# A change to a kernel

A Trainium2 kernel in raw Bass for eight cores. Each change is traced through the code before it is run; then its result is given, and at the end why.

## The inputs

From the reference program:

~~~python
D_MODEL = 2048
BATCH = 8
SEQ = 2048
DEPTH = 1
HEAD_DIM = 128
N_ATTN_HEADS = 12
N_MLSTM_HEADS = 4
ATTN_WIDTH = N_ATTN_HEADS * HEAD_DIM
MLSTM_WIDTH = N_MLSTM_HEADS * HEAD_DIM
MIX_WIDTH = ATTN_WIDTH + MLSTM_WIDTH
WINDOWS = (128, 512, 2048)
DILATIONS = (1, 4, 16)
PAD_MULT = max(WINDOWS)
ROPE_THETA = 10000.0
MLSTM_CHUNK = 128
MLSTM_CONV = 4
D_FF = 5632
FFN_CONV = 3
EPS = 1e-6
IN_WIDTH = 3 * ATTN_WIDTH + 4 * MLSTM_WIDTH + 2 * N_MLSTM_HEADS
IN_SPLITS = (ATTN_WIDTH, 2 * ATTN_WIDTH, 3 * ATTN_WIDTH,
             3 * ATTN_WIDTH + MLSTM_WIDTH, 3 * ATTN_WIDTH + 2 * MLSTM_WIDTH,
             3 * ATTN_WIDTH + 3 * MLSTM_WIDTH, 3 * ATTN_WIDTH + 4 * MLSTM_WIDTH,
             3 * ATTN_WIDTH + 4 * MLSTM_WIDTH + N_MLSTM_HEADS)
kernel_name = 'hymba_mlstm_dilated_attn_convffn'
def setup_inputs(seed: int = 0) -> dict:
    key = jax.random.key(seed)
    ks = jax.random.split(key, 17)
    f32 = jnp.float32
    nrm = jax.random.normal
    x = nrm(ks[0], (BATCH, SEQ, D_MODEL), f32)
    norm_mix_g = 1.0 + 0.02 * nrm(ks[1], (DEPTH, D_MODEL), f32)
    w_in = nrm(ks[2], (DEPTH, D_MODEL, IN_WIDTH), f32) * D_MODEL ** -0.5
    q_norm_g = 1.0 + 0.02 * nrm(ks[3], (DEPTH, HEAD_DIM), f32)
    k_norm_g = 1.0 + 0.02 * nrm(ks[4], (DEPTH, HEAD_DIM), f32)
    mlstm_conv_w = nrm(ks[5], (DEPTH, MLSTM_CONV, 2 * MLSTM_WIDTH), f32) * MLSTM_CONV ** -0.5
    mlstm_conv_b = 0.02 * nrm(ks[6], (DEPTH, 2 * MLSTM_WIDTH), f32)
    b_igate = 0.1 * nrm(ks[7], (DEPTH, N_MLSTM_HEADS), f32)
    b_fgate = jnp.linspace(3.0, 6.0, N_MLSTM_HEADS, dtype=f32)[None, :] + 0.1 * nrm(ks[8], (DEPTH, N_MLSTM_HEADS), f32)
    mlstm_norm_g = 1.0 + 0.02 * nrm(ks[9], (DEPTH, MLSTM_WIDTH), f32)
    w_out = nrm(ks[10], (DEPTH, MIX_WIDTH, D_MODEL), f32) * MIX_WIDTH ** -0.5
    norm_ffn_g = 1.0 + 0.02 * nrm(ks[11], (DEPTH, D_MODEL), f32)
    w_up = nrm(ks[12], (DEPTH, D_MODEL, 2 * D_FF), f32) * D_MODEL ** -0.5
    ffn_conv_w = nrm(ks[13], (DEPTH, FFN_CONV, 2 * D_FF), f32) * FFN_CONV ** -0.5
    ffn_conv_b = 0.02 * nrm(ks[14], (DEPTH, 2 * D_FF), f32)
    w_down = nrm(ks[15], (DEPTH, D_FF, D_MODEL), f32) * D_FF ** -0.5
    return {'x': x, 'norm_mix_g': norm_mix_g, 'w_in': w_in, 'q_norm_g': q_norm_g, 'k_norm_g': k_norm_g,
            'mlstm_conv_w': mlstm_conv_w, 'mlstm_conv_b': mlstm_conv_b, 'b_igate': b_igate, 'b_fgate': b_fgate,
            'mlstm_norm_g': mlstm_norm_g, 'w_out': w_out, 'norm_ffn_g': norm_ffn_g, 'w_up': w_up,
            'ffn_conv_w': ffn_conv_w, 'ffn_conv_b': ffn_conv_b, 'w_down': w_down}
~~~

## The kernel

This version passes the check below. Parts that the changes do not touch are left out, as marked.

~~~python
import numpy as np
import concourse.bass as bass
import concourse.mybir as mybir
from concourse.bass_utils import run_bass_kernel_spmd
F32 = mybir.dt.float32
BF16 = mybir.dt.bfloat16
AF = mybir.ActivationFunctionType
ALU = mybir.AluOpType
S = 2048
D = 2048
P = 128
KC = 16
TT = 512
NT = 4
NHA = 12
NHM = 4
DFF = 5632
NFC = 44
# ... lines 19 to 26 stand in the diff
CF_QG = CF_G2 + 16
CF_KG = CF_QG + 1
CF_MCW = CF_KG + 1
CF_MCB = CF_MCW + 32
# ... lines 31 to 34 left out
NCF = CF_FCB + 88
TA = 256
NTA = S // TA
NST = 19
LAG = 7
NPT = 8
NCH = 16
HS = 1024
# ... lines 43 to 55 stand in the diff
    _T = _t // 2
    _w = [("v", _T, 2 * (_t % 2)), ("v", _T, 2 * (_t % 2) + 1)]
    if _t % 2:
        _w += [("og", _T, 0), ("og", _T, 1)]
    elif _T:
        _w += [("og", _T - 1, 2), ("og", _T - 1, 3)]
    SEQ1 += _w[:1] + ([("ss", _t + 1)] if _t < 7 else []) + ([("sq", _t + 2)] if _t < 6 else []) + _w[1:]
SEQ1 += [("og", 3, 2), ("og", 3, 3)]
GI = {ev: n for n, ev in enumerate([ev for ev in SEQ1 if ev[0] in ("v", "og")])}
NIT = NCH + 4
def fillers(it):
    k = it + 2
    return range(48 * k // NIT, 48 * (k + 1) // NIT)
# ... lines 69 to 74 stand in the diff
    w_qk = nc.dram_tensor("w_qk", [16 * P, KC * 256], F32, kind="ExternalInput").ap()
    w_v = nc.dram_tensor("w_v", [5 * P, KC * 512], F32, kind="ExternalInput").ap()
    w_g = nc.dram_tensor("w_g", [P, KC * 8], F32, kind="ExternalInput").ap()
    w_out = nc.dram_tensor("w_out", [D, D], F32, kind="ExternalInput").ap()
    w_up = nc.dram_tensor("w_up", [D, 2 * DFF], F32, kind="ExternalInput").ap()
    w_down = nc.dram_tensor("w_down", [DFF, D], F32, kind="ExternalInput").ap()
    cbd = nc.dram_tensor("cb", [P, NCB], F32, kind="ExternalInput").ap()
    cfd = nc.dram_tensor("cf", [P, NCF], F32, kind="ExternalInput").ap()
    csd = nc.dram_tensor("cs", [P, 2 * S], F32, kind="ExternalInput").ap()
    outT = nc.dram_tensor("outT", [D, S], F32, kind="ExternalOutput").ap()
    mixd = nc.dram_tensor("mixd", [D, S], BF16, kind="Internal").ap()
    x1d = nc.dram_tensor("x1d", [D, S], F32, kind="Internal").ap()
# ... lines 87 to 90 left out
    x_res = xsl.rearrange("(a p) (k t) -> p k a t", p=P, t=TA)
    mixd_v = mixd.rearrange("(kc p) t -> p kc t", p=P)
# ... lines 93 to 95 left out
    cb = nc.alloc_sbuf_tensor("cbs", [P, NCB], BF16)
    cf = nc.alloc_sbuf_tensor("cfs", [P, NCF], F32)
    wg = nc.alloc_sbuf_tensor("wg", [P, KC, 8], BF16)
    arena = nc.alloc_sbuf_tensor("arena", [P, ARENA_B // 2], BF16)
    def aview(boff, nelem, dt):
        nb = nelem * (4 if dt == F32 else 2)
        assert boff % 4 == 0 and boff + nb <= ARENA_B, (boff, nb)
        a = arena[:, boff // 2:(boff + nb) // 2]
        return a.bitcast(F32) if dt == F32 else a
    def b1view(boff, nelem, dt):
        nb = nelem * (4 if dt == F32 else 2)
        assert boff + nb <= 65536
        a = big1[:, boff // 2:(boff + nb) // 2]
        return a.bitcast(F32) if dt == F32 else a
    def bc_ap(base, dims):
        return bass.AP(base.tensor, base.offset, [list(base.ap[0])] + [list(d) for d in dims])
    ps = [nc.alloc_psum_tensor("ps%d" % i, [P, 512], F32) for i in range(8)]
    psb = [ps[i].bitcast(BF16) for i in range(8)]
    ident = cb[:, CB_ID:CB_ID + 128]
# ... lines 115 to 124 stand in the diff
    def w16(i):
        return wbuf[:, 8192 * i:8192 * (i + 1)]
    def cols512(i):
# ... lines 128 to 146 left out
    def r4(off, dt=F32):
# ... lines 148 to 173 left out
    sc_rs = [aview(16384 + i * 8192 + 2048, TT, F32) for i in range(2)]
    sc_t1 = [aview(16384 + i * 8192 + 4096, TT, F32) for i in range(2)]
    sc_t2 = [aview(16384 + i * 8192 + 6144, TT, F32) for i in range(2)]
    qTb = [aview(32768 + i * 4096, S, BF16) for i in range(2)]
    kTb = [aview(40960 + i * 4096, S, BF16) for i in range(2)]
    vbase = [49152, 65536]
    Vb = [[aview(vbase[i] + l * 4096, S, BF16).rearrange("p (b d) -> p b d", d=128) for l in range(3)]
          for i in range(2)]
    ptb = [aview(77824 + i * 1024, TT, BF16) for i in range(NPT)]
# ... lines 183 to 201 stand in the diff
    d_w = [sem("d_w%d" % i) for i in range(2)]
    d_xs = [sem("d_xs%d" % i) for i in range(3)]
    s_asq, s_ass, s_aln, s_ars, s_hT = sem("a_sq"), sem("a_ss"), sem("a_ln"), sem("a_rs"), sem("a_hT")
    s_g1, s_ge = sem("g1"), sem("ge")
    s_xz, s_xev, s_tap, s_cv1, s_hal, s_sl = sem("xz"), sem("xev"), sem("tap"), sem("cv1"), sem("hal"), sem("sl")
    s_gp, s_gt, s_e0, s_e1, s_lf, s_bp, s_ib, s_eb = (sem("gp"), sem("gt"), sem("e0"), sem("e1"), sem("lf"),
                                                      sem("bp"), sem("ib"), sem("eb"))
    s_f, s_fe = sem("f"), sem("fe")
    d_vst = [sem("d_vst%d" % i) for i in range(2)]
    s_dc = sem("dc")
    s_lr, s_p0, s_E, s_sc, s_kt = sem("lr"), sem("p0"), sem("E"), sem("sc"), sem("kt")
    s_dm1, s_dm2, s_st, s_qs, s_wk, s_kw = sem("dm1"), sem("dm2"), sem("st"), sem("qs"), sem("wk"), sem("kw")
    s_kv, s_R, s_cst, s_cbf, s_nS = sem("kv"), sem("R"), sem("cst"), sem("cbf"), sem("nS")
    s_mx, s_dl, s_dn, s_h1, s_hg, s_sqh = sem("mx"), sem("dl"), sem("dn"), sem("h1"), sem("hg"), sem("sqh")
    s_t4, s_l4, s_rsm, s_h2, s_hm = sem("t4"), sem("l4"), sem("rsm"), sem("h2"), sem("hm")
    d_hm = sem("d_hm")
# ... lines 218 to 229 stand in the diff
    d_xr2 = [sem("d_xr2%d" % i) for i in range(2)]
    d_ot = [sem("d_ot%d" % i) for i in range(2)]
    W_MV, W_OG, W_MQK = (2, 16), (0, 16), [(2, 32), (3, 16), (0, 32), (1, 16)]
    W_V = [(2, 48), (0, 48), (2, 64)]
    W_H = [(h % 4, [48, 16, 64, 16][h % 4] + 16 * (h // 4 + 1)) for h in range(NHA)]
# ... lines 235 to 238 left out
    w_need = []
# ... lines 240 to 243 left out
    def slot512(i):
        return cols512(i % 2)
    def slot256(i):
        return w16(i % 2)[:, 0:22 * 256].rearrange("p (k n) -> p k n", n=256)
    def bC(hf, jb):
        return NB_HALF * hf + jb
# ... lines 250 to 255 left out
    def v_item(b):
        return (b // NST,) + VSEQ[b % NST]
# ... lines 258 to 263 left out
    def v_before(h, name, T):
        if name == "b":
            return NST * (h - 2) + VSEQ.index(("b", 3)) + 1
        u = 15 * h + SSEQ.index((name, T)) - 4 - NPT
        if u < 0:
            return 0
# ... lines 270 to 283 stand in the diff
        e.dma_start(out=cb[:], in_=cbd).then_inc(d_cb, 16)
        load16(2, w_v, 0)
        load16(0, w_v, 1)
# ... lines 287 to 308 left out
        for i in range(NBLK):
            sl = d_w[i % 2]
# ... lines 311 to 332 left out
            else:
                jb2, kh = (k - 26) // 2, (k - 26) % 2
                e.dma_start(out=slot256(i),
                            in_=w_down_v[:, kh * 22:(kh + 1) * 22, jb2 * 256:(jb2 + 1) * 256]).then_inc(sl, 16)
    def sp_program(e):
        e.dma_start(out=cf[:], in_=cfd).then_inc(d_cf, 16)
        for tt in range(NTA):
# ... lines 340 to 342 left out
        def v_store(f):
            vb, i = f // 16, f % 16
            c0 = 512 * vb
# ... lines 346 to 362 left out
        def v_load(h):
            c0, V = h * 128, Vb[h % 2]
            if h >= 2:
                e.wait_ge(s_pv, NST * (h - 1))
            e.dma_start(out=V[0], in_=vd.rearrange("(i k) c -> k i c", k=128)[:, :, c0:c0 + 128]).then_inc(d_V[h % 2], 16)
            for T in range(4):
                e.dma_start(out=V[1][:, 4 * T:4 * (T + 1), :],
                            in_=vd[512 * T:512 * (T + 1), c0:c0 + 128].rearrange("(j i) c -> j i c", i=4)).then_inc(d_V[h % 2], 16)
            e.dma_start(out=V[2], in_=vd.rearrange("(j r) c -> j r c", r=16)[:, :, c0:c0 + 128]).then_inc(d_V[h % 2], 16)
# ... lines 372 to 375 left out
        v_load(0)
        v_load(1)
        def out_store(o):
# ... lines 379 to 441 stand in the diff
        for o in range(2):
            e.wait_ge(d_ot[o], 16 * 32)
    def pe_program(e):
        def sum_squares(tt):
            e.wait_ge(s_asq, tt + 1)
            if tt >= 2:
                e.wait_ge(s_aln, tt - 1)
            for kc in range(KC):
                mm = e.matmul(ps[2 + tt % 2][:, 0:TA], ones, sqA[:, kc, :], start=(kc == 0), stop=(kc == KC - 1))
            mm.then_inc(s_ass, 1)
# ... lines 452 to 455 left out
        def m_values(n, T, s):
# ... lines 457 to 461 left out
            sl = cols512(W_MV[0] // 2)
            for kc in range(KC):
                mm = e.matmul(bank[:], hT[:, kc, c * 128:(c + 1) * 128], sl[:, kc, :], start=(kc == 0), stop=(kc == KC - 1))
            mm.then_inc(s_g1, 1)
        def m_qk(n, p, T, i):
# ... lines 467 to 471 left out
            sl = cols256(W_MQK[h][0])
            for kc in range(KC):
                mm = e.matmul(bank[:], sl[:, kc, part * 128:(part + 1) * 128], hT[:, kc, T * TT:(T + 1) * TT],
                              start=(kc == 0), stop=(kc == KC - 1))
            mm.then_inc(s_g1, 1)
        def m_gates(n, T, h):
# ... lines 478 to 480 left out
            for kc in range(KC):
                mm = e.matmul(bank[:], cols512(W_OG[0] // 2)[:, kc, h * 128:(h + 1) * 128], hT[:, kc, T * TT:(T + 1) * TT],
# ... lines 483 to 493 left out
        for c in range(16):
            for kc in range(KC):
                mm = e.matmul(ps[7][:, c * 8:(c + 1) * 8], hT[:, kc, c * 128:(c + 1) * 128], wg[:, kc, :],
# ... lines 497 to 504 left out
        for c in range(16):
            mm = e.matmul(ps[6][:, c * 4:(c + 1) * 4], triu, lf[:, c, :], start=True, stop=True)
        mm.then_inc(s_bp, 1)
        def v_proj(f):
# ... lines 509 to 513 left out
            sl = cols512(W_V[vb][0] // 2)
            for kc in range(KC):
                mm = e.matmul(ps[f % 2][:], hT[:, kc, i * 128:(i + 1) * 128], sl[:, kc, :],
                              start=(kc == 0), stop=(kc == KC - 1))
            mm.then_inc(s_f, 1)
        def chunk_decay(c):
# ... lines 520 to 524 left out
            for h in range(4):
                mm = e.matmul(ps[2][:, h * 128:(h + 1) * 128], lfrep[:, h, :], triu, start=True, stop=True)
# ... lines 527 to 541 left out
        def chunk_state(c):
            st_, qs_, kw_ = st2[c % 2], qs2[c % 2], kw2[c % 2]
            if c < NCH - 1:
# ... lines 545 to 547 left out
                for h in range(4):
                    bk, o = ps[6 + h // 2], (h % 2) * 256
                    e.matmul(bk[:, o:o + 128], kw_[:, h, :], mvt[:, c, h * 128:(h + 1) * 128], start=True, stop=True)
                    mm = e.matmul(bk[:, o + 128:o + 256], kw_[:, h, :], ones, start=True, stop=True)
# ... lines 552 to 556 left out
            for h in range(4):
# ... lines 558 to 563 left out
                mm = e.matmul(ps[5][:, hs], ones, st_[:, hs], start=(c == 0), stop=True)
# ... lines 565 to 592 left out
        def proj_half(h, g, half):
            n, part, tt = 8 * h + g, g // 4, g % 4
# ... lines 595 to 601 left out
            sl = cols256(h % 4)
            for kc in range(8 * half, 8 * half + 8):
                mm = e.matmul(ps[n % 2][:], sl[:, kc, part * 128:(part + 1) * 128], hT[:, kc, tt * TT:(tt + 1) * TT],
# ... lines 605 to 616 left out
        def scores(a):
            h, name, T = s_item(a)
            q, k = qTb[h % 2], kTb[h % 2]
            if a % NST == 0:
                e.wait_ge(s_qk, 8 * (h + 1))
            if a >= 2:
                e.wait_ge(s_ex, a - 1)
            else:
                e.wait_ge(s_nS, NCH)
            bank = ps[4 + a % 2]
            for i in range(1 if col0(name, T) else 0, 4):
# ... lines 628 to 640 stand in the diff
            h, name, T = v_item(b)
            V1, V2, V3 = Vb[h % 2]
            num, den = ps[6], ps[7]
            if b % NST == 0:
                e.wait_ge(d_V[h % 2], 96 * (h // 2 + 1))
# ... lines 646 to 658 stand in the diff
                for i in range(i0, 4):
# ... lines 660 to 681 stand in the diff
                for k in half_slots(16 * h + 2 * g):
                    att_slot(k)
                proj_half(h, g, 1)
                if 8 * h + g > 0:
# ... lines 686 to 719 stand in the diff
                    e.wait_ge(d_w[bU(hf, ub) % 2], w_need[bU(hf, ub)])
                sl = slot512(bU(hf, ub))
                for gv in range(2):
# ... lines 723 to 741 stand in the diff
                        if kh == 0 and jb2 >= 2:
                            e.wait_ge(s_de, L - 7)
                        for k in range(22):
                            mm = e.matmul(bank[:], sl[:, k, jc2 * 128:(jc2 + 1) * 128],
                                          actT[:, kh * 22 + k, t2 * TT:(t2 + 1) * TT],
                                          start=(kh == 0 and k == 0), stop=(kh == 1 and k == 21))
                        if kh == 1:
                            mm.then_inc(s_d, 1)
                    if kh == 0:
                        mm.then_inc(s_dk, 1)
    def act_program(e):
        def square(tt):
            e.wait_ge(d_xs[tt % 3], 16 * (tt // 3 + 1))
# ... lines 755 to 774 left out
        def silu(m):
            p, T, i = m // 16, (m // 4) % 4, m % 4
            h = 2 * p + i // 2
            dst = mq if i % 2 == 0 else mk
# ... lines 779 to 871 left out
        def norm_out(m):
# ... lines 873 to 879 left out
            e.wait_ge(s_ln, m + 1)
            e.activation(out=sc_rs[m % 2], in_=sc_rs[m % 2], func=AF.Exp, scale=-0.5).then_inc(s_rs, 1)
        def scores_out(a):
# ... lines 883 to 886 left out
            if v_before(h, name, T) > 0:
                e.wait_ge(s_pv, v_before(h, name, T))
            if name == "b":
                e.activation(out=p3b[h % 2][:, 512 * T:512 * (T + 1)], in_=ps[4 + a % 2][:], func=AF.Exp).then_inc(s_ex, 1)
            else:
# ... lines 892 to 899 stand in the diff
            if o >= 2:
                e.wait_ge(s_ost, o - 1)
            e.activation(out=recb[o % 2], in_=ps[7][:], func=AF.Ln).then_inc(s_oln, 1)
            e.wait_ge(s_oln, o + 1)
            e.activation(out=recb[o % 2], in_=recb[o % 2], func=AF.Exp, scale=-1.0).then_inc(s_rec, 1)
# ... lines 905 to 912 stand in the diff
                for k in half_slots(16 * h + 2 * g):
                    att_slot(k)
                proj_out(n)
                if n > 0:
# ... lines 917 to 949 stand in the diff
                        if cp < 2:
                            e.wait_ge(s_g, GH + 32)
                        e.activation(out=y[:, 0:2], in_=halo[:, j, :], func=AF.Copy)
                    e.wait_ge(s_ev, u1)
                    if hf == 0:
# ... lines 955 to 965 stand in the diff
            e.wait_ge(d_xs[tt % 3], 16 * (tt // 3 + 1))
            for kc in range(KC):
                v = e.scalar_tensor_tensor(out=hT[:, kc, tt * TA:(tt + 1) * TA], in0=xs[tt % 3][:, kc, :],
                                           scalar=cf[:, CF_G1 + kc:CF_G1 + kc + 1], in1=rsA[tt % 2],
                                           op0=ALU.mult, op1=ALU.mult)
# ... lines 971 to 994 left out
        for tt in range(NTA):
# ... lines 996 to 1098 left out
        def rotate(m):
            i, h, tt = m % 2, m // 8, m % 4
            tsl = slice(tt * TT, (tt + 1) * TT)
            e.wait_ge(s_nm, m + 1)
            e.tensor_tensor(out=sc_t2[i], in0=ps[3][:], in1=sin2[:, tsl], op=ALU.mult).then_inc(s_t2, 1)
            e.tensor_tensor(out=sc_t1[i], in0=sc_qg[i], in1=cos2[:, tsl], op=ALU.mult).then_inc(s_t1, 1)
            e.wait_ge(s_t2, m + 1)
            e.wait_ge(s_t1, m + 1)
            e.tensor_tensor(out=sc_t1[i], in0=sc_t1[i], in1=sc_t2[i], op=ALU.add).then_inc(s_ta, 1)
            e.wait_ge(s_ta, m + 1)
# ... lines 1109 to 1142 stand in the diff
                for k in half_slots(16 * h + 2 * g):
                    att_slot(k)
                if n > 0:
                    rotate(n - 1)
# ... lines 1147 to 1170 stand in the diff
                    if hf == 0:
                        e.memset(y[:, 0:2], 0.0)
# ... lines 1173 to 1181 stand in the diff
                        if k == 0:
                            e.wait_ge(s_c1, ei + 1)
                        e.scalar_tensor_tensor(out=a, in0=y[:, k:k + HS], scalar=cf[:, CF_FCW + j * 3 + k:CF_FCW + j * 3 + k + 1],
# ... lines 1185 to 1191 stand in the diff
                    L = 32 * hf + 4 * jb2 + q4
                    e.wait_ge(s_d, L + 1)
# ... lines 1194 to 1200 stand in the diff
    pe_program(nc.tensor)
    act_program(nc.scalar)
    dve_program(nc.vector)
    return nc
def _consts():
    cbn = np.zeros((P, NCB), np.float32)
    i = np.arange(P)
    cbn[i, CB_ID + i] = 1.0
    cbn[:, CB_ONE:CB_ONE + 128] = 1.0
    for m in range(64):
# ... lines 1211 to 1224 stand in the diff
    cos = np.cos(ang).astype(np.float32)
    sin = np.sin(ang).astype(np.float32)
    cs = np.concatenate([np.concatenate([cos, cos], 0), np.concatenate([sin, sin], 0)], 1)
    return cbn, np.ascontiguousarray(cs)
def _params(inp):
    cfn = np.zeros((P, NCF), np.float32)
# ... lines 1231 to 1250 left out
def kernel(**inputs):
# ... lines 1252 to 1255 left out
    cbn, cs = _consts()
# ... lines 1257 to 1273 left out
~~~

## The check

Each version is built for the chip and then run in the instruction-level simulator with its race detector on. The run must end, and the outputs must be finite and agree with the reference within bounds. A version can fail by a data race, a semaphore race, a deadlock, NaN or inf, wrong values, a read of memory that it has not written, or a refusal by the build. The simulator fills memory that was never written with NaN and refuses most reads of bytes that still belong to an earlier tile.

## Change 1, to the kernel above

~~~diff
--- before.py
+++ after.py
@@ -19,8 +19,8 @@
 INW = 6664
 EPS = 1e-6
 LNSC = float(np.log(128.0 ** -0.5))
-CB_ID, CB_ONE, CB_PSG, CB_MOWN, CB_MPREV, CB_MOWN4, CB_MPREV4, CB_MOWN1 = 0, 128, 256, 384, 896, 1408, 1920, 2432
-NCB = 2944
+CB_ID, CB_ONE, CB_PSG, CB_MOWN, CB_MPREV = 0, 128, 256, 384, 896
+NCB = 1408
 CF_TRIU = 0
 CF_G1 = 128
 CF_G2 = CF_G1 + 16
@@ -43,13 +43,21 @@
 YW = 1026
 XPW = 516
 GH = 32 + 176
-ARENA_B = 106048
+ARENA_B = 109120
 SSEQ = [("b", b) for b in range(4)]
 VSEQ = []
 for _T in range(4):
     _n = ["o1", "p1", "o2"] + (["p2"] if _T else [])
     SSEQ += [(n, _T) for n in _n]
     VSEQ += [(n, _T) for n in ["b"] + _n]
+V_AT = []
+for _v, (_n, _T) in enumerate(VSEQ):
+    if _n == "b":
+        V_AT += [[]]
+    elif _n == "o1":
+        V_AT += [[_v - 1, _v]]
+    else:
+        V_AT += [[_v]]
 V_LAST = [v for v in range(NST) if v == NST - 1 or VSEQ[v + 1][1] != VSEQ[v][1]]
 SEQ1 = [("sq", 0), ("ss", 0), ("sq", 1)]
 for _t in range(8):
@@ -69,6 +77,9 @@
 def half_slots(hg):
     return range(max(0, NST * (hg - 18) // 16), max(0, NST * (hg - 17) // 16))
 SLOTS_IN_PROJ = NST * (16 * NHA - 18) // 16
+OUT_PART = {SLOTS_IN_PROJ + 8: 0, SLOTS_IN_PROJ + 10: 1}
+FIN = [SLOTS_IN_PROJ + d for d in (15, 16, 17, 19, 21, 22, 23, 24, 25, 26, 27, 28)]
+HL = NHA - 1
 def build():
     nc = bass.Bass("TRN2", target_bir_lowering=False)
     xsl = nc.dram_tensor("xsl", [NTA * P, KC * TA], F32, kind="ExternalInput").ap()
@@ -115,10 +126,7 @@
     ones = cb[:, CB_ONE:CB_ONE + 128]
     psgn = cb[:, CB_PSG:CB_PSG + 128]
     mown = cb[:, CB_MOWN:CB_MOWN + 512]
-    mown1 = cb[:, CB_MOWN1:CB_MOWN1 + 512]
     mprev = cb[:, CB_MPREV:CB_MPREV + 512]
-    mown4 = cb[:, CB_MOWN4:CB_MOWN4 + 512]
-    mprev4 = cb[:, CB_MPREV4:CB_MPREV4 + 512]
     triu = cf[:, CF_TRIU:CF_TRIU + 128]
     def w8(i):
         return wbuf[:, 4096 * i:4096 * (i + 1)]
@@ -183,19 +191,27 @@
     p3b = [aview(86016 + i * 4096, S, BF16) for i in range(2)]
     recb = [aview(94208 + i * 2048, TT, F32) for i in range(2)]
     ostb = [aview(98304 + i * 1024, TT, BF16) for i in range(2)]
-    mixh = b1view(0, KC * HS, BF16).rearrange("p (k t) -> p k t", t=HS)
-    h2p = b1view(32768, KC * HS, BF16).rearrange("p (k t) -> p k t", t=HS)
+    numb = [aview(100352 + i * 2048, TT, F32) for i in range(2)]
+    regA, regB = 0, 32768
+    def tokens(off):
+        return b1view(off, KC * HS, BF16).rearrange("p (k t) -> p k t", t=HS)
+    mixh, h2p = [tokens(regA), tokens(regB)], [tokens(regB), tokens(regA)]
     actT = aview(0, NFC * HS, BF16).rearrange("p (c t) -> p c t", t=HS)
     rs2 = aview(90112, HS, F32)
     halo = aview(94208, 176, F32).rearrange("p (j w) -> p j w", w=2)
-    xr = [aview(i * 2048, TT, F32) for i in range(4)]
-    x1t = [aview(8192 + i * 2048, TT, F32) for i in range(2)]
-    sq2 = [aview(12288 + i * 1024, TT, BF16) for i in range(2)]
-    ybuf = [[b1view((si * 2 + gv) * YW * 4, YW, F32) for gv in range(2)] for si in range(2)]
-    ag = b1view(4 * YW * 4, HS, F32)
-    av = b1view(4 * YW * 4 + 4096, HS, F32)
-    xr2 = [b1view(4 * YW * 4 + 8192 + i * 2048, TT, F32) for i in range(2)]
-    otb = [ag[:, 0:TT], av[:, 0:TT]]
+    xr = [[aview(o + i * 2048, TT, F32) for i in range(3)] for o in (0, 95616)]
+    x1t = [[aview(o + 6144 + i * 2048, TT, F32) for i in range(3)] for o in (0, 95616)]
+    sq2 = [[aview(o + i * 1024, TT, BF16) for i in range(2)] for o in (12288, 90112)]
+    def by_half(off, n):
+        return [b1view(o + off, n, F32) for o in (regA, regB)]
+    ybuf = [[[b1view(o + (si * 2 + gv) * YW * 4, YW, F32) for gv in range(2)] for si in range(2)] for o in (regA, regB)]
+    ag, av = by_half(4 * YW * 4, HS), by_half(4 * YW * 4 + 4096, HS)
+    xr2 = [[b1view(o + 4 * YW * 4 + 8192 + i * 2048, TT, F32) for i in range(2)] for o in (regA, regB)]
+    otb = [[ag[hf][:, 0:TT], av[hf][:, 0:TT]] for hf in range(2)]
+    def out_item(i):
+        return 4 * (i // 8) + i % 4, (i // 4) % 2
+    def third(n, o):
+        return (n - o + 2) // 3
     sem = nc.alloc_semaphore
     d_cb, d_cf, d_wg, d_cs = sem("d_cb"), sem("d_cf"), sem("d_wg"), sem("d_cs")
     d_w8 = [sem("d_w8%d" % i) for i in range(4)]
@@ -218,12 +234,13 @@
     s_pj, s_pev, s_nm, s_ln, s_rs = sem("pj"), sem("pev"), sem("nm"), sem("ln"), sem("rs")
     s_t2, s_t1, s_ta, s_qk = sem("t2"), sem("t1"), sem("ta"), sem("qk")
     s_S, s_ex, s_mk, s_pv = sem("S"), sem("ex"), sem("mk"), sem("pv")
-    s_oln, s_rec, s_ost = sem("oln"), sem("rec"), sem("ost")
+    s_oln, s_rec, s_num, s_ost = sem("oln"), sem("rec"), sem("num"), sem("ost")
     d_ost = [sem("d_ost%d" % i) for i in range(2)]
     d_V = [sem("d_V%d" % i) for i in range(2)]
     d_mix = [sem("d_mix%d" % i) for i in range(2)]
-    d_xr = [sem("d_xr%d" % i) for i in range(4)]
-    d_x1 = [sem("d_x1%d" % i) for i in range(2)]
+    d_mixl = [sem("d_mixl%d" % i) for i in range(2)]
+    d_xr = [sem("d_xr%d" % i) for i in range(3)]
+    d_x1 = [sem("d_x1%d" % i) for i in range(3)]
     s_g, s_ev, s_sq, s_ss, s_rl, s_rs2 = sem("g"), sem("ev"), sem("sq"), sem("ss"), sem("rl"), sem("rs2")
     s_id, s_c1, s_cv, s_si, s_mu = sem("id"), sem("c1"), sem("cv"), sem("si"), sem("mu")
     s_dk, s_d, s_de = sem("dk"), sem("d"), sem("de")
@@ -270,14 +287,13 @@
         return NST * (u // 15) + VSEQ.index(SSEQ[u % 15 + 4]) + 1
     def col0(name, T):
         return 128 if name == "p1" and T == 0 else 0
+    def v_steps(k):
+        j = k - LAG
+        if j < 0 or j >= NST * NHA:
+            return []
+        return [(j // NST * NST + v, v in V_LAST) for v in V_AT[j % NST]]
     def by16(t):
-        return t[:].rearrange("p (r j) -> p r j", j=128)
-    def near(t, i):
-        return by16(t)[:, :, 8 * i:8 * (i + 1)]
-    def every4(t, r, T):
-        return by16(t)[:, r::4, 32 * T:32 * (T + 1)]
-    def tile_cols(t):
-        return t[:].rearrange("p (r j) -> p r j", j=32)
+        return t[:].rearrange("p (j r) -> p r j", r=16)
     def pool_program(e):
         def load16(slot, src, blk):
             e.dma_start(out=w8(slot) if src is w_qk else w16(slot // 2), in_=src[blk * P:(blk + 1) * P, :]).then_inc(d_w8[slot], 16)
@@ -379,63 +395,80 @@
             h, T = o // NT, o % NT
             e.wait_ge(s_ost, o + 1)
             e.dma_start(out=mixd[h * 128:(h + 1) * 128, T * TT:(T + 1) * TT], in_=ostb[o % 2]).then_inc(d_ost[o % 2], 16)
-        def mix_load(hf, k0, k1):
-            for t2 in range(2):
-                t0 = hf * HS + t2 * TT
-                e.dma_start(out=mixh[:, k0:k1, t2 * TT:(t2 + 1) * TT], in_=mixd_v[:, k0:k1, t0:t0 + TT]).then_inc(d_mix[t2], 16)
-        for o in range(44):
+        def mix_load(hf, t2, k0, k1, landed):
+            t0 = hf * HS + t2 * TT
+            e.dma_start(out=mixh[hf][:, k0:k1, t2 * TT:(t2 + 1) * TT], in_=mixd_v[:, k0:k1, t0:t0 + TT]).then_inc(landed[t2], 16)
+        def x_load(hf, i):
+            n, (jc, t2) = 32 * hf + i, out_item(i)
+            if i >= 3:
+                e.wait_ge(s_ev, GH * hf + i - 2)
+            a0 = 4 * hf + 2 * t2
+            e.dma_start(out=xr[hf][n % 3].rearrange("p (a t) -> p a t", t=TA), in_=x_res[:, jc, a0:a0 + 2, :]).then_inc(d_xr[n % 3], 16)
+        def x1_store(hf, i):
+            n, (jc, t2) = 32 * hf + i, out_item(i)
+            if i + 2 < 32:
+                x_load(hf, i + 2)
+            e.wait_ge(s_ev, GH * hf + i + 1)
+            t0 = hf * HS + t2 * TT
+            e.dma_start(out=x1d[jc * 128:(jc + 1) * 128, t0:t0 + TT], in_=x1t[hf][n % 3]).then_inc(d_x1[n % 3], 16)
+        for o in range(42):
             out_store(o)
             if o % NT == NT - 1 and o // NT + 2 < NHA:
                 v_load(o // NT + 2)
         e.wait_ge(s_pj, 8 * NHA)
         for o in range(2):
-            e.wait_ge(d_ost[o], 16 * 22)
-        mix_load(0, 12, 16)
-        mix_load(0, 0, 11)
-        for o in range(44, 48):
+            e.wait_ge(d_ost[o], 16 * 21)
+        for t2 in range(2):
+            mix_load(0, t2, 0, HL, d_mix)
+            mix_load(0, t2, 12, 16, d_mix)
+        e.wait_ge(s_qk, 8 * NHA)
+        x_load(0, 0)
+        x_load(0, 1)
+        for o in range(42, 45):
             out_store(o)
-        for o in range(2):
-            e.wait_ge(d_ost[o], 16 * 24)
-        mix_load(0, 11, 12)
+        e.wait_ge(d_ost[0], 16 * 23)
+        mix_load(0, 0, HL, HL + 1, d_mixl)
+        for i in range(3):
+            x1_store(0, i)
+        out_store(45)
+        e.wait_ge(d_ost[1], 16 * 23)
+        mix_load(0, 1, HL, HL + 1, d_mixl)
+        for i in range(3, 7):
+            x1_store(0, i)
+        out_store(46)
+        for i in range(7, 12):
+            x1_store(0, i)
+        out_store(47)
         for hf in range(2):
             hoff = hf * HS
             if hf == 1:
-                e.wait_ge(s_de, 32)
+                x_load(1, 0)
+                x_load(1, 1)
+            for i in range(0 if hf else 12, 32):
+                x1_store(hf, i)
+            for o in range(3):
+                e.wait_ge(d_x1[o], 16 * third(32 * (hf + 1), o))
+            e.wait_ge(s_g, GH * hf + 32)
+            if hf == 0:
+                e.wait_ge(s_g, GH)
                 for o in range(2):
-                    e.wait_ge(d_ot[o], 16 * 16)
-                mix_load(1, 0, 16)
-            def xload(i):
-                jc, t2 = i // 2, i % 2
-                if i >= 4:
-                    e.wait_ge(s_ev, GH * hf + i - 3)
-                e.dma_start(out=xr[i % 4].rearrange("p (a t) -> p a t", t=TA), in_=x_res[:, jc, 4 * hf + 2 * t2:4 * hf + 2 * t2 + 2, :]
-                            ).then_inc(d_xr[i % 4], 16)
-            xload(0)
-            xload(1)
-            for i in range(32):
-                jc, t2 = i // 2, i % 2
-                if i + 2 < 32:
-                    xload(i + 2)
-                e.wait_ge(s_ev, GH * hf + i + 1)
-                e.dma_start(out=x1d[jc * 128:(jc + 1) * 128, hoff + t2 * TT:hoff + (t2 + 1) * TT], in_=x1t[i % 2]
-                            ).then_inc(d_x1[i % 2], 16)
-            for o in range(2):
-                e.wait_ge(d_x1[o], 16 * 16 * (hf + 1))
-            e.wait_ge(s_g, GH * hf + 32)
+                    e.wait_ge(d_ost[o], 16 * 24)
+                for t2 in range(2):
+                    mix_load(1, t2, 0, 16, d_mix)
             for jb2 in range(8):
                 L0 = 32 * hf + 4 * jb2
                 def x1load(q4):
                     jc, t2 = jb2 * 2 + q4 // 2, q4 % 2
                     if L0 + q4 >= 2:
                         e.wait_ge(s_de, L0 + q4 - 1)
-                    e.dma_start(out=xr2[q4 % 2], in_=x1d[jc * 128:(jc + 1) * 128, hoff + t2 * TT:hoff + (t2 + 1) * TT]
+                    e.dma_start(out=xr2[hf][q4 % 2], in_=x1d[jc * 128:(jc + 1) * 128, hoff + t2 * TT:hoff + (t2 + 1) * TT]
                                 ).then_inc(d_xr2[q4 % 2], 16)
                 x1load(0)
                 x1load(1)
                 for q4 in range(4):
                     jc, t2 = jb2 * 2 + q4 // 2, q4 % 2
                     e.wait_ge(s_de, L0 + q4 + 1)
-                    e.dma_start(out=outT[jc * 128:(jc + 1) * 128, hoff + t2 * TT:hoff + (t2 + 1) * TT], in_=otb[q4 % 2]
+                    e.dma_start(out=outT[jc * 128:(jc + 1) * 128, hoff + t2 * TT:hoff + (t2 + 1) * TT], in_=otb[hf][q4 % 2]
                                 ).then_inc(d_ot[q4 % 2], 16)
                     if q4 + 2 < 4:
                         x1load(q4 + 2)
@@ -628,13 +661,13 @@
                 cols = slice(128 * i, 128 * (i + 1))
                 if name == "b":
                     r = 4 * T + i
-                    kk, qq = k[:, r::16], q[:, 128 * r:128 * (r + 1)]
+                    kk, qq = k[:, r::16], q[:, r::16]
                 elif name[1] == "1":
-                    j = 4 * T + i - (name == "p1")
-                    kk, qq = k[:, 128 * j:128 * (j + 1)], near(q, 4 * T + i)
+                    j, t = 4 * T + i - (name == "p1"), 4 * T + i
+                    kk, qq = k[:, 128 * j:128 * (j + 1)], q[:, 128 * t:128 * (t + 1)]
                 else:
                     j = T - (name == "p2")
-                    kk, qq = k[:, 512 * j + i:512 * (j + 1):4], every4(q, i, T)
+                    kk, qq = k[:, 512 * j + i:512 * (j + 1):4], q[:, 512 * T + i:512 * (T + 1):4]
                 mm = e.matmul(bank[:, cols], kk, qq, start=True, stop=True)
             mm.then_inc(s_S, 1)
         def values(b):
@@ -646,13 +679,14 @@
             e.wait_ge(s_mk, s_of(h, name, T))
             first = name == "b"
             if first and (h or T):
-                e.wait_ge(s_ost, NT * h + T)
+                e.wait_ge(s_num, NT * h + T)
+                e.wait_ge(s_oln, NT * h + T)
             if name == "b":
-                p3 = by16(p3b[h % 2])
+                p3 = p3b[h % 2][:].rearrange("p (r j) -> p r j", j=128)
                 for r in range(16):
-                    e.matmul(num[:, 32 * r:32 * (r + 1)], V3[:, r, :], p3[:, r, 32 * T:32 * (T + 1)], start=(r == 0), stop=False,
+                    e.matmul(num[:, r::16], V3[:, r, :], p3[:, r, 32 * T:32 * (T + 1)], start=(r == 0), stop=False,
                              skip_group_check=True)
-                mm = e.matmul(tile_cols(den), ones, p3[:, :, 32 * T:32 * (T + 1)], start=True, stop=False, skip_group_check=True)
+                mm = e.matmul(by16(den), ones, p3[:, :, 32 * T:32 * (T + 1)], start=True, stop=False, skip_group_check=True)
             else:
                 pt = ptb[pt_of(h, name, T)]
                 i0 = 1 if col0(name, T) else 0
@@ -660,22 +694,22 @@
                     p_i = pt[:, 128 * i:128 * (i + 1)]
                     if name[1] == "1":
                         v = V1[:, 4 * T + i - (name == "p1"), :]
-                        o = tile_cols(num)[:, :, 8 * i:8 * (i + 1)]
+                        o = num[:, 128 * i:128 * (i + 1)]
                     else:
                         v = V2[:, 4 * (T - (name == "p2")) + i, :]
-                        o = tile_cols(num)[:, i::4, :]
+                        o = num[:, i::4]
                     e.matmul(o, v, p_i, start=False, stop=False, skip_group_check=True)
                 if name[1] == "1":
-                    o = den[:].rearrange("p (r i j) -> p i r j", i=4, j=8)[:, i0:4, :, :]
+                    o = den[:, 128 * i0:512]
                 else:
-                    o = den[:].rearrange("p (a r j) -> p r a j", r=4, j=32)
+                    o = den[:].rearrange("p (m i) -> p i m", i=4)
                 mm = e.matmul(o, ones, pt[:, 128 * i0:512], start=False, stop=False, skip_group_check=True)
             mm.then_inc(s_pv, 1)
         def att_slot(k):
             if k < NST * NHA:
                 scores(k)
-            if LAG <= k < NST * NHA + LAG:
-                values(k - LAG)
+            for b, last in v_steps(k):
+                values(b)
         for h in range(NHA):
             for g in range(8):
                 proj_half(h, g, 0)
@@ -686,34 +720,54 @@
                     normsum(8 * h + g - 1)
                 for k in half_slots(16 * h + 2 * g + 1):
                     att_slot(k)
+        def out_group(hf, i, blocks):
+            u, (jc, t2) = GH * hf + i, out_item(i)
+            wb = bC(hf, i // 8)
+            if 0 in blocks:
+                if i % 8 == 0:
+                    e.wait_ge(d_w[wb % 2], w_need[wb])
+                if i % 8 == 0 or i == 4:
+                    e.wait_ge(d_mix[t2], [32, 48][hf])
+                if i >= 2:
+                    e.wait_ge(s_ev, u - 1)
+                elif hf == 0:
+                    e.wait_ge(s_pev, 8 * NHA)
+                else:
+                    e.wait_ge(s_de, 28)
+            if hf == 0 and HL in blocks and i % 4 == 0 and i < 8:
+                e.wait_ge(d_mixl[t2], 16)
+            for kc in blocks:
+                mm = e.matmul(ps[u % 2][:], slot512(wb)[:, kc, (jc % 4) * 128:(jc % 4 + 1) * 128],
+                              mixh[hf][:, kc, t2 * TT:(t2 + 1) * TT], start=(kc == 0), stop=(kc == HL), skip_group_check=True)
+            if HL in blocks:
+                mm.then_inc(s_g, 1)
+        OUT_K = [kc for kc in range(KC) if kc != HL]
+        def sumsq(hf, i):
+            t2 = out_item(i)[1]
+            e.wait_ge(s_sq, 32 * hf + i + 1)
+            if i % 4 == 0 and i < 8:
+                if hf == 0:
+                    e.wait_ge(s_ln, 8 * NHA)
+                    e.wait_ge(s_t2, 8 * NHA)
+                else:
+                    e.wait_ge(s_de, 28)
+            e.matmul(ps[2 + t2][:], ones, sq2[hf][i % 2], start=(i % 4 == 0 and i < 8), stop=(i % 4 == 3 and i >= 24),
+                     skip_group_check=True).then_inc(s_ss, 1)
         normsum(8 * NHA - 1)
         for k in range(SLOTS_IN_PROJ, NST * NHA + LAG):
             att_slot(k)
-        e.wait_ge(s_ost, NT * NHA)
-        e.wait_ge(s_t2, 8 * NHA)
+            if k in OUT_PART:
+                out_group(0, OUT_PART[k], OUT_K)
+            if k in FIN:
+                i = FIN.index(k)
+                out_group(0, i, [HL] if i < 2 else OUT_K + [HL])
+                if i >= 2:
+                    sumsq(0, i - 2)
         for hf in range(2):
-            def sumsq(i):
-                n = 32 * hf + i
-                e.wait_ge(s_sq, n + 1)
-                e.matmul(ps[6 + i % 2][:], ones, sq2[i % 2], start=(i < 2), stop=(i >= 30)).then_inc(s_ss, 1)
-            if hf == 1:
-                e.wait_ge(s_de, 32)
-            for i in range(32):
-                u, jb, jc4, t2 = GH * hf + i, i // 8, (i // 2) % 4, i % 2
-                if i % 8 == 0:
-                    e.wait_ge(d_w[bC(hf, jb) % 2], w_need[bC(hf, jb)])
-                if i < 2:
-                    e.wait_ge(d_mix[t2], [48, 64][hf])
-                if u >= 4:
-                    e.wait_ge(s_ev, u - 3)
-                sl = slot512(bC(hf, jb))
-                for kc in range(KC):
-                    mm = e.matmul(ps[u % 4][:], sl[:, kc, jc4 * 128:(jc4 + 1) * 128], mixh[:, kc, t2 * TT:(t2 + 1) * TT],
-                                  start=(kc == 0), stop=(kc == KC - 1))
-                mm.then_inc(s_g, 1)
-                if i > 0:
-                    sumsq(i - 1)
-            sumsq(31)
+            for i in range(0 if hf else len(FIN), 32):
+                out_group(hf, i, OUT_K + [HL])
+                if i >= 2:
+                    sumsq(hf, i - 2)
             for cp in range(NFC):
                 ub = cp // 2
                 if cp % 2 == 0:
@@ -723,19 +777,31 @@
                     c0 = gv * 256 + (cp % 2) * 128
                     for t2 in range(2):
                         u = GH * hf + 32 + 4 * cp + 2 * gv + t2
-                        e.wait_ge(s_ev, u - 3)
+                        if cp > 0:
+                            e.wait_ge(s_ev, u - 3)
+                        elif hf == 0:
+                            e.wait_ge(s_ex, NST * NHA)
+                            e.wait_ge(s_num, NT * NHA)
+                            e.wait_ge(s_oln, NT * NHA)
+                        else:
+                            e.wait_ge(s_de, 32)
                         for kc in range(KC):
-                            mm = e.matmul(ps[u % 4][:], sl[:, kc, c0:c0 + 128], h2p[:, kc, t2 * TT:(t2 + 1) * TT],
+                            mm = e.matmul(ps[4 + u % 4][:], sl[:, kc, c0:c0 + 128], h2p[hf][:, kc, t2 * TT:(t2 + 1) * TT],
                                           start=(kc == 0), stop=(kc == KC - 1))
                         mm.then_inc(s_g, 1)
-            e.wait_ge(s_ev, GH * (hf + 1))
+                        if cp == 0 and gv == 0 and t2 == 0:
+                            sumsq(hf, 30)
+                            sumsq(hf, 31)
             e.wait_ge(s_rs2, hf + 1)
-            e.wait_ge(s_mu, NFC * (hf + 1))
             for jb2 in range(8):
                 for kh in range(2):
                     i = bD(hf, jb2, kh)
                     e.wait_ge(d_w[i % 2], w_need[i])
                     sl = slot256(i)
+                    if jb2 == 0:
+                        e.wait_ge(s_mu, NFC * hf + 22 * (kh + 1))
+                    if jb2 == 1 and kh == 0:
+                        e.wait_ge(s_ev, GH * (hf + 1))
                     for q4 in range(4):
                         L, jc2, t2 = 32 * hf + 4 * jb2 + q4, q4 // 2, q4 % 2
                         bank = ps[4 * (jb2 % 2) + q4]
@@ -892,8 +958,6 @@
                 c0 = col0(name, T)
                 e.activation(out=ptb[pt_of(h, name, T)][:, c0:TT], in_=ps[4 + a % 2][:, c0:TT], func=AF.Exp).then_inc(s_ex, 1)
         def values_out(b):
-            if b % NST not in V_LAST:
-                return
             h, name, T = v_item(b)
             o = NT * h + T
             e.wait_ge(s_pv, b + 1)
@@ -905,8 +969,9 @@
         def att_slot(k):
             if k < NST * NHA:
                 scores_out(k)
-            if LAG <= k < NST * NHA + LAG:
-                values_out(k - LAG)
+            for b, last in v_steps(k):
+                if last:
+                    values_out(b)
         for h in range(NHA):
             for g in range(8):
                 n = 8 * h + g
@@ -917,33 +982,37 @@
                     norm_out(n - 1)
                 for k in half_slots(16 * h + 2 * g + 1):
                     att_slot(k)
+        def out_norm(hf, i):
+            n, (jc, t2) = 32 * hf + i, out_item(i)
+            e.wait_ge(s_ev, GH * hf + i + 1)
+            e.activation(out=h2p[hf][:, jc, t2 * TT:(t2 + 1) * TT], in_=x1t[hf][n % 3], func=AF.Copy,
+                         scale=cf[:, CF_G2 + jc:CF_G2 + jc + 1])
+            if n >= 2:
+                e.wait_ge(s_ss, n - 1)
+            e.activation(out=sq2[hf][i % 2], in_=x1t[hf][n % 3], func=AF.Square).then_inc(s_sq, 1)
         norm_out(8 * NHA - 1)
         for k in range(SLOTS_IN_PROJ, NST * NHA + LAG):
             att_slot(k)
+            if k - 2 in FIN:
+                out_norm(0, FIN.index(k - 2))
         for hf in range(2):
-            for i in range(32):
-                n, jc, t2 = 32 * hf + i, i // 2, i % 2
-                e.wait_ge(s_ev, GH * hf + i + 1)
-                e.activation(out=h2p[:, jc, t2 * TT:(t2 + 1) * TT], in_=x1t[i % 2], func=AF.Copy,
-                             scale=cf[:, CF_G2 + jc:CF_G2 + jc + 1])
-                if n >= 2:
-                    e.wait_ge(s_ss, n - 1)
-                e.activation(out=sq2[i % 2], in_=x1t[i % 2], func=AF.Square).then_inc(s_sq, 1)
+            if hf == 1:
+                for o in range(2):
+                    e.wait_ge(d_ot[o], 16 * 16)
+            for i in range(0 if hf else len(FIN) - 2, 32):
+                out_norm(hf, i)
             e.wait_ge(s_ss, 32 * (hf + 1))
             if hf == 1:
                 e.wait_ge(s_ev, GH)
             for t2 in range(2):
-                a = e.activation(out=rs2[:, t2 * TT:(t2 + 1) * TT], in_=ps[6 + t2][:], func=AF.Ln, scale=1.0 / D, bias=EPS)
+                a = e.activation(out=rs2[:, t2 * TT:(t2 + 1) * TT], in_=ps[2 + t2][:], func=AF.Ln, scale=1.0 / D, bias=EPS)
             a.then_inc(s_rl, 1)
             e.wait_ge(s_rl, hf + 1)
             e.activation(out=rs2, in_=rs2, func=AF.Exp, scale=-0.5).then_inc(s_rs2, 1)
-            if hf == 1:
-                for o in range(2):
-                    e.wait_ge(d_ot[o], 16 * 16)
             for cp in range(NFC):
                 q = NFC * hf + cp
                 for gv in range(2):
-                    ei, j, y = 2 * q + gv, cp + NFC * gv, ybuf[cp % 2][gv]
+                    ei, j, y = 2 * q + gv, cp + NFC * gv, ybuf[hf][cp % 2][gv]
                     u1 = GH * hf + 32 + 4 * cp + 2 * gv + 2
                     if hf == 1:
                         e.wait_ge(s_cv, ei - 3)
@@ -955,11 +1024,11 @@
                         e.activation(out=halo[:, j, :], in_=y[:, HS:HS + 2], func=AF.Copy)
                     if q >= 1:
                         e.wait_ge(s_mu, q)
-                    e.activation(out=ag if gv == 0 else av, in_=y[:, 2:2 + HS], func=AF.Identity,
+                    e.activation(out=ag[hf] if gv == 0 else av[hf], in_=y[:, 2:2 + HS], func=AF.Identity,
                                  scale=cf[:, CF_FCW + j * 3 + 2:CF_FCW + j * 3 + 3],
                                  bias=cf[:, CF_FCB + j:CF_FCB + j + 1]).then_inc(s_id, 1)
                 e.wait_ge(s_cv, 2 * q + 1)
-                e.activation(out=ag, in_=ag, func=AF.Silu).then_inc(s_si, 1)
+                e.activation(out=ag[hf], in_=ag[hf], func=AF.Silu).then_inc(s_si, 1)
     def dve_program(e):
         def norm_x(tt):
             e.wait_ge(s_ars, tt + 1)
@@ -1109,34 +1178,38 @@
             e.wait_ge(s_rs, m + 1)
             if h >= 2:
                 e.wait_ge(s_S, NST * (h - 1))
-            if m % 8 < 4:
-                dst = by16(qTb[h % 2])[:, :, 32 * tt:32 * (tt + 1)].rearrange("p r j -> p j r")
-                e.tensor_tensor(out=dst, in0=sc_t1[i].rearrange("p (j r) -> p j r", r=16),
-                                in1=sc_rs[i].rearrange("p (j r) -> p j r", r=16), op=ALU.mult).then_inc(s_qk, 1)
-            else:
-                e.tensor_tensor(out=kTb[h % 2][:, tsl], in0=sc_t1[i], in1=sc_rs[i], op=ALU.mult).then_inc(s_qk, 1)
+            e.tensor_tensor(out=(qTb if m % 8 < 4 else kTb)[h % 2][:, tsl], in0=sc_t1[i], in1=sc_rs[i], op=ALU.mult).then_inc(s_qk, 1)
         def mask(a):
             h, name, T = s_item(a)
             c0 = col0(name, T)
             t = p3b[h % 2][:, 512 * T:512 * (T + 1)] if name == "b" else ptb[pt_of(h, name, T)][:, c0:TT]
-            mk_ = {"b": mown, "o1": mown1, "p1": mprev, "o2": mown4, "p2": mprev4}[name]
+            mk_ = mprev if name[0] == "p" else mown
             e.wait_ge(s_ex, a + 1)
             e.tensor_tensor(out=t, in0=t, in1=mk_[:, c0:TT], op=ALU.mult).then_inc(s_mk, 1)
-        def values_out(b):
-            if b % NST not in V_LAST:
-                return
+        def num_out(b):
+            h, name, T = v_item(b)
+            o = NT * h + T
+            e.wait_ge(s_pv, b + 1)
+            if o >= 2:
+                e.wait_ge(s_ost, o - 1)
+            e.tensor_copy(out=numb[o % 2], in_=ps[6][:]).then_inc(s_num, 1)
+        def divide(b):
             h, name, T = v_item(b)
             o = NT * h + T
             e.wait_ge(s_rec, o + 1)
+            e.wait_ge(s_num, o + 1)
             if o >= 2:
                 e.wait_ge(d_ost[o % 2], 16 * (o // 2))
-            e.tensor_tensor(out=ostb[o % 2].rearrange("p (j r) -> p r j", r=16), in0=tile_cols(ps[6]),
-                            in1=tile_cols(recb[o % 2]), op=ALU.mult).then_inc(s_ost, 1)
+            e.tensor_tensor(out=ostb[o % 2], in0=numb[o % 2], in1=recb[o % 2], op=ALU.mult).then_inc(s_ost, 1)
         def att_slot(k):
             if k < NST * NHA:
                 mask(k)
-            if LAG <= k < NST * NHA + LAG:
-                values_out(k - LAG)
+            for b, last in v_steps(k - 1):
+                if last:
+                    divide(b)
+            for b, last in v_steps(k):
+                if last:
+                    num_out(b)
         for h in range(NHA):
             for g in range(8):
                 n = 8 * h + g
@@ -1147,24 +1220,28 @@
                 for k in half_slots(16 * h + 2 * g + 1):
                     att_slot(k)
         rotate(8 * NHA - 1)
-        for k in range(SLOTS_IN_PROJ, NST * NHA + LAG):
+        def out_add(hf, i):
+            n, u = 32 * hf + i, GH * hf + i
+            e.wait_ge(s_g, u + 1)
+            e.wait_ge(d_xr[n % 3], 16 * (n // 3 + 1))
+            if n >= 3:
+                e.wait_ge(s_sq, n - 2)
+                e.wait_ge(d_x1[n % 3], 16 * (n // 3))
+            e.tensor_tensor(out=x1t[hf][n % 3], in0=ps[u % 2][:], in1=xr[hf][n % 3], op=ALU.add).then_inc(s_ev, 1)
+        for k in range(SLOTS_IN_PROJ, NST * NHA + LAG + 1):
             att_slot(k)
+            if k - 1 in FIN:
+                out_add(0, FIN.index(k - 1))
         for hf in range(2):
-            for i in range(32):
-                n, u = 32 * hf + i, GH * hf + i
-                e.wait_ge(s_g, u + 1)
-                e.wait_ge(d_xr[i % 4], 16 * (8 * hf + i // 4 + 1))
-                if n >= 2:
-                    e.wait_ge(s_sq, n - 1)
-                    e.wait_ge(d_x1[i % 2], 16 * (n // 2))
-                e.tensor_tensor(out=x1t[i % 2], in0=ps[u % 4][:], in1=xr[i % 4], op=ALU.add).then_inc(s_ev, 1)
+            for i in range(0 if hf else len(FIN), 32):
+                out_add(hf, i)
             e.wait_ge(s_rs2, hf + 1)
-            for o in range(2):
-                e.wait_ge(d_x1[o], 16 * 16 * (hf + 1))
+            for o in range(3):
+                e.wait_ge(d_x1[o], 16 * third(32 * (hf + 1), o))
             for cp in range(NFC):
                 q = NFC * hf + cp
                 for gv in range(2):
-                    ei, j, y = 2 * q + gv, cp + NFC * gv, ybuf[cp % 2][gv]
+                    ei, j, y = 2 * q + gv, cp + NFC * gv, ybuf[hf][cp % 2][gv]
                     if ei >= 4:
                         e.wait_ge(s_id, ei - 3)
                         e.wait_ge(s_cv, ei - 3)
@@ -1173,9 +1250,9 @@
                     for t2 in range(2):
                         u = GH * hf + 32 + 4 * cp + 2 * gv + t2
                         e.wait_ge(s_g, u + 1)
-                        e.tensor_tensor(out=y[:, 2 + t2 * TT:2 + (t2 + 1) * TT], in0=ps[u % 4][:],
+                        e.tensor_tensor(out=y[:, 2 + t2 * TT:2 + (t2 + 1) * TT], in0=ps[4 + u % 4][:],
                                         in1=rs2[:, t2 * TT:(t2 + 1) * TT], op=ALU.mult).then_inc(s_ev, 1)
-                    a = ag if gv == 0 else av
+                    a = ag[hf] if gv == 0 else av[hf]
                     e.wait_ge(s_ev, GH * hf + 32 + 4 * cp + 2 * gv + 2)
                     e.wait_ge(s_id, ei + 1)
                     for k in (1, 0):
@@ -1185,7 +1262,7 @@
                                                in1=a, op0=ALU.mult, op1=ALU.add).then_inc(s_c1 if k else s_cv, 1)
                 e.wait_ge(s_cv, 2 * q + 2)
                 e.wait_ge(s_si, q + 1)
-                e.tensor_tensor(out=actT[:, cp, :], in0=ag, in1=av, op=ALU.mult).then_inc(s_mu, 1)
+                e.tensor_tensor(out=actT[:, cp, :], in0=ag[hf], in1=av[hf], op=ALU.mult).then_inc(s_mu, 1)
             e.wait_ge(s_mu, NFC * (hf + 1))
             for jb2 in range(8):
                 for q4 in range(4):
@@ -1194,7 +1271,7 @@
                     e.wait_ge(d_xr2[q4 % 2], 16 * (L // 2 + 1))
                     if L >= 2:
                         e.wait_ge(d_ot[q4 % 2], 16 * (L // 2))
-                    e.tensor_tensor(out=otb[q4 % 2], in0=ps[4 * (jb2 % 2) + q4][:], in1=xr2[q4 % 2],
+                    e.tensor_tensor(out=otb[hf][q4 % 2], in0=ps[4 * (jb2 % 2) + q4][:], in1=xr2[hf][q4 % 2],
                                     op=ALU.add).then_inc(s_de, 1)
     pool_program(nc.gpsimd)
     sp_program(nc.sync)
@@ -1211,14 +1288,9 @@
         cbn[m + 64, CB_PSG + m] = -1.0
         cbn[m, CB_PSG + m + 64] = 1.0
     own = (i[:, None] <= i[None, :]).astype(np.float32)
-    near = 16 * (i % 8) + i // 8
-    own1 = (i[:, None] <= near[None, :]).astype(np.float32)
-    prev1 = (i[:, None] >= near[None, :]).astype(np.float32)
-    far = 4 * (i % 32) + i // 32
-    own4 = (i[:, None] <= far[None, :]).astype(np.float32)
-    prev4 = (i[:, None] >= far[None, :]).astype(np.float32)
-    for c0, m in ((CB_MOWN, own), (CB_MOWN1, own1), (CB_MPREV, prev1), (CB_MOWN4, own4), (CB_MPREV4, prev4)):
-        cbn[:, c0:c0 + 512] = np.tile(m, (1, 4))
+    prev = (i[:, None] >= i[None, :]).astype(np.float32)
+    cbn[:, CB_MOWN:CB_MOWN + 512] = np.tile(own, (1, 4))
+    cbn[:, CB_MPREV:CB_MPREV + 512] = np.tile(prev, (1, 4))
     half = 64
     inv_freq = (10000.0 ** (-np.arange(half, dtype=np.float32) / half)).astype(np.float32)
     ang = np.arange(S, dtype=np.float32)[None, :] * inv_freq[:, None]
~~~

### Trace

1. Hunks in order.
- Constants: `NCB` 2944 to 1408, `ARENA_B` 106048 to 109120; new `V_AT`, `OUT_PART`, `FIN`, `HL`.
- Buffers: `numb`; per-half `mixh`, `h2p`, `xr`, `x1t`, `sq2`, `ybuf`, `ag`, `av`, `xr2`, `otb`.
- Semaphores: `s_num`, `d_mixl` new; `d_xr`, `d_x1` three each.
- `v_steps`, `by16`; SP interleaves stores, mix loads and x traffic.
- PE: q in token order, value outputs in token order, out-projection groups in the attention tail, up banks `4 + u % 4`, finer down waits.
- ACT: `out_norm` in the tail. DVE: `num_out`, `divide`, `out_add`.
- Consts: two masks.

2. Space. `cb` loses 1536 bf16 columns, 3072 bytes; the arena gains 109120-106048 = 3072. The total is unchanged. `numb` ends at 104448; `x1t[1]` ends at 95616+6144+6144 = 107904; the `by_half` set ends at 16416+8192+4096 = 28704, under 32768. All fit.

3. Token order. For "b" the query is `q[:, r::16]`, so `p3b` column 128r+j is token 16j+r. `p3[:, r, 32T:32T+32]` goes to `num[:, r::16]`: tokens 512T+16j'+r. `by16(den)` gives (r, j) against the same rhs. "o2" uses `q[:, 512*T+i:...:4]` with `num[:, i::4]`, and den "p i m" against pt columns 128i+m. "o1" is contiguous. With natural order, own is k<=q and prev is k>=q for both dilations, as the permuted masks meant. Values agree.

4. Accumulate bits. r=0 has `start=True`, which by the Trainium skill's PSUM page clears the whole bank's bits; the other r find clear bits and overwrite their own columns. Later matmuls add.

5. Does delaying "b" break counts? `V_AT` for "b" is empty and "o1" issues [v-1, v], so `s_pv` order is unchanged. Last steps of head 11 (base 209) fall at k=219, 224, 229, 234. DVE `num_out` runs there; `divide` one slot later at 220, 225, 230, 235, and its loop ends at 235. The next tile's "b" waits for `s_num` and `s_oln`, which cover banks 6 and 7. `numb` reuse waits `s_ost` o-1, `recb` likewise.

6. Can the tail deadlock? `SLOTS_IN_PROJ` = 206, so OUT_PART is 214, 216 and FIN is 221,222,223,225,227..234. Group 0 at 214 needs `d_mix` 32: two loads per t2 after `o<42`, whose last divide (head 10, T1) is at 206, and after `s_pj` 96. Group 0's HL at 221 needs `d_mixl[0]`: store 44 follows the divide at 220. DVE adds item 0 at 222; PE item 2 at 223 waits `s_ev` 1. SP then does x1 stores 0-2 (DVE 222 to 224), store 45 (divide at 225), and `d_mixl[1]`, needed by PE item 4 at 227. Item 3's x load is issued in `x1_store(0,1)`, before DVE 226. Store 46 follows x1 store 6 (DVE 230), whose divide comes earlier in slot 230. Item 9 (DVE 233) needs x load 9, issued in `x1_store(0,7)`. Item 11 is at DVE 235 after divide 47. Every wait points to an earlier slot.

7. ACT side: `k - 2 in FIN` covers items 0..9 by slot 234, and the main loop starts at 10. PE sumsq i-2 at item 6 (229) needs ACT item 4 at 229, which needs `s_ev` 5 from DVE 228, which needs PE item 4 at 227. At 234 ACT `values_out` needs PE's values, issued before group 11; DVE's `num_out` at 234 likewise. No cycle.

8. DRAM reads of `mixd`. Heads 0-10, T0/T1 end at o=41; 42 stores give 21 per parity, the count awaited. o=44 gives even count 23, o=45 odd count 23. Half 1 waits 24 each. The ordering line for heads 12-15 is not printed, and the loads keep their later position behind the same stretch.

9. Are the early tail buffers free? `xr[0]`, `x1t[0]`, `sq2[0]` lie in arena 0..14336. The occupants' definitions are left out, but `sc_rs[0]` begins above 16384, and x loads wait `s_qk` 96, after every rotate's read of `cos2` and `sin2`. `mixh[0]` and `h2p[0]` replace `hT` in `big1`; the load follows `s_pj` 96.

10. Banks. Groups use 0/1 after `s_pev` 96; sumsq uses 2/3 after `s_ln` and `s_t2` 96; scores keep 4/5 and values 6/7. The up phase enters 4-7 after `s_ex` 228, `s_num` 48, `s_oln` 48. Half 1: groups and sumsq wait `s_de` 28, and `jb2` 6 (L 24..27) holds banks 0-3; up waits `s_de` 32. Down `jb2` 0 uses 0-3 after `s_rs2`; `jb2` 1 waits all `s_ev`. Finer `s_mu` waits of 22 and 44 match `kh`.

11. Does the first up group read unfinished `h2p`? sumsq 30 and 31 come after it. It reads t2=0 only, whose last item is `out_item(27)`. Sumsq 29 already waited `s_sq` 30, and the Square follows the Copy on ACT, which the skill calls strict FIFO. The t2=1 group follows sumsq 31. Closed.

12. Half turnover. `mixh[1]` overwrites `h2p[0]` after `s_g` 208. `h2p[1]` overwrites region A after both `d_ot` reach 256, hence after `xr2[0]` and `otb[0]`. `ybuf[1]` writes follow `s_g` GH+32 on ACT and `s_rs2` 2 on DVE, past the last `mixh[1]` read. `sq2[1]` lies on `rs2`; its first write waits `s_ev` 209, after half 0's last `rs2` read, and `rs2` is rewritten after `s_ss` 64.

13. Rotation by three. `third(32,·)` = 11, 11, 10 and `third(64,·)` = 22, 21, 21, the true counts. n=32 waits `d_xr[2]` 176, its 11th load. `x1t` reuse waits `s_sq` n-2 and `d_x1` 16*(n//3), covering n-3.

14. `num_out` is one PSUM input to an fp32 SBUF copy; `divide` reads SBUF only: legal. The riskiest access is the first up group's read of `h2p` before the last sumsq; `e.wait_ge(s_sq, 32 * hf + i + 1)` for i=29 closes it. No fault stands, so a pass is forecast, with left-out arena and weight lines as the remaining doubt.

Verdict before the run: it passes the check (chance of passing: 86 in 100).

### Result

The version passed the check. It also gave the right result on a Trainium2 chip.

## Why change 1 passed

A near version deadlocked:

~~~text
DeadlockException: Deadlock detected!
simulate(): machine quiescent with 5 timeline(s) still parked — deadlock:
  Core 0: DVE waits for PE, PE waits for ACT, ACT waits for DVE.
  Core 0: DVE is stuck at I-26598 (EventSemaphore, just after kernel.py:1230): g (Sem198) is 13 and must be >= 14. PE I-9863 (Matmult, kernel.py:740) would add 1, but comes 18 instructions after I-9845, where PE is stuck; 401 more instructions would add to it.
[cut]
~~~

From that version to this one:

~~~diff
--- before.py
+++ after.py
@@ -79,5 +79,5 @@
 SLOTS_IN_PROJ = NST * (16 * NHA - 18) // 16
 OUT_PART = {SLOTS_IN_PROJ + 8: 0, SLOTS_IN_PROJ + 10: 1}
-FIN = [SLOTS_IN_PROJ + d for d in (15, 16, 17, 19, 21, 22, 23, 24, 25, 26, 27, 28, 29)]
+FIN = [SLOTS_IN_PROJ + d for d in (15, 16, 17, 19, 21, 22, 23, 24, 25, 26, 27, 28)]
 HL = NHA - 1
 def build():
~~~

The place most easily broken is the hand-over from the slot loops to the plain loops. PE and ACT run `range(SLOTS_IN_PROJ, NST * NHA + LAG)`, slots 206 to 234; DVE runs to 235. The plain loops start at `len(FIN)`, or `len(FIN) - 2` on ACT, which is right only if the slot loop on that engine has run exactly the items below that index. The line ending in `27, 28)]` has twelve entries, the last at slot 234. PE does groups 0 to 11, DVE (`k - 1 in FIN`) adds 0 to 11, and ACT (`k - 2 in FIN`) norms 0 to 9 and resumes at 10.

The near version's extra 29 is slot 235. PE skips group 12 and sumsq 10, DVE skips add 12, ACT skips norm 10, yet the loops resume at 13, 13 and 11. `s_g` reaches 13 after group 13, and DVE's `out_add(0, 13)` needs 14, as the message prints. PE's wait is likely `s_sq` 12 in `sumsq(0, 11)`, with 11 squares done: the sumsq matmul, one wait and group 14's sixteen matmuls make the 18 instructions. ACT likely waits for `s_ev` 13, with 12 adds done. This rule comes from the code; the message confirms the circle.

The trace in hindsight. The forecast was right. Step 7 decided it: "items 0..9 by slot 234, and the main loop starts at 10" is the count the near version breaks; steps 5 and 6 give DVE's end at 235 and the last `FIN` slot, 234.

Step 6 is false in "Every wait points to an earlier slot": PE group 6 at 229 is followed by sumsq 4, whose square ACT issues in the same slot, 229. Step 7 follows that pair correctly through DVE 228 to PE 227, so no cycle arises.

Steps 8 and 9 rested partly on left-out lines (the stores of heads 12 to 15, the earlier arena occupants). The simulator pass settles those doubts for its own check, and the chip run gave the right result.

To carry over. When work items are scheduled at listed slots of a loop and a later loop resumes at the list's length, check on each engine, with its own slot offset, that the listed slots inside that engine's range are exactly the items below its resume index; here ACT, two slots behind, leaves out the last two and resumes two earlier.
